# Two-layer transformer trunk with mixed attention, memory cross-attention and feed-forward blocks

A Trainium2 kernel in raw Bass, and a series of changes to it. Each change is traced through the code, then its result is given.

The sync engine streams weights in pairs of tiles into four `raw` slots, and the tensor engine multiplies each tile with activations that are kept as a high part and a remainder. The scalar engine copies high parts (`heads`, counted by `split_hi`) and the vector engine subtracts them to form remainders (`rests`, counted by `split_lo`), both from transposes that the tensor engine leaves in PSUM. While a weight group streams, each of the tensor, scalar and vector engines can advance a `side` generator that prepares operands, norms and attention between tiles. The gpsimd queue loads the small rows and the gains of the later norms. Every order between engines comes from explicit semaphore counts such as `hi_ready`, `tile_used`, `xturn_done` and `small_loaded`.

## The inputs

The reference program's inputs, by name, type and shape:

~~~text
x: float32 [1, 256, 2048]
mem: float32 [1, 256, 2048]
mem_norm: float32 [2048]
mem_wkv: float32 [2048, 1024]
norms: float32 [2, 6, 2048]
xattn_wq: float32 [2, 2048, 512]
xattn_wo: float32 [2, 512, 2048]
ffn_w1: float32 [2, 2048, 8192]
ffn_w2: float32 [2, 8192, 2048]
ab_w_in: float32 [1, 2048, 6152]
ab_w_out: float32 [1, 2048, 2048]
fox_b_f: float32 [1, 8]
diff_lambda: float32 [1, 4, 128]
diff_subln: float32 [1, 256]
cd_w_in: float32 [1, 2048, 4160]
cd_w_out: float32 [1, 2048, 2048]
mla_q_norm: float32 [1, 512]
mla_kv_norm: float32 [1, 512]
mla_w_uq: float32 [1, 512, 1536]
mla_w_ukv: float32 [1, 512, 2048]
~~~

## The kernel

This version passes the check below. Parts that the changes do not touch are left out, as marked.

~~~python
from contextlib import ExitStack
import math
import numpy as np
import concourse.bass as bass
from concourse import mybir
F32 = mybir.dt.float32
F32R = mybir.dt.float32r
ALU = mybir.AluOpType
ACT = mybir.ActivationFunctionType
AX_X = mybir.AxisListType.X
P = 128
SEQ = 256
HALVES = SEQ // P
D = 2048
CH = D // P
FFN = 4 * D
BLOCKS = FFN // 1024
EPS = 1e-6
HD = 128
FOX_W = 1024
DIFF_HEADS = 4
MLA_ROPE = 64
MLA_QK = HD + MLA_ROPE
MEM_LEN = 256
XW = 512
SCALE = HD ** -0.5
MLA_SCALE = MLA_QK ** -0.5
LAM_INIT = 0.8 - 0.6 * math.exp(0.0)
MASKED = -1e36
RAW = 4
RING = 4
TILE = 1024
LEAD = 3
C_ID, C_TRI, C_ONE, C_DIST, C_MASK, C_COS, C_SIN, C_END = np.cumsum([0, 128, 128, 128, 384, 384, 64, 64]).tolist()
GROUPS = [
# ... lines 36 to 48 left out
OUT_GROUPS = ("abo0", "abo1", "cdo0", "cdo1", "xo00", "xo01", "xo10", "xo11")
FFN_GROUPS = 3 * BLOCKS
FFN_TILES = BLOCKS * (16 + 2 * 8)
# ... lines 52 to 72 left out
PLAN = plan_groups()
SPLITS = running([("mem", 8), ("a0", 8), ("o0a", 4), ("o0b", 4), ("x0", 8), ("xo0", 2), ("f0", 8), ("h0", 4 * BLOCKS),
                  ("a1", 8), ("c1", 4), ("o1a", 4), ("o1b", 4), ("x1", 8), ("xo1", 2), ("f1", 8), ("h1", 4 * BLOCKS)])
TURN_BANKS = [("gain", 1), ("mem_k", 2), ("cum", 1), ("fq", 4), ("fk", 4), ("dq", 4), ("dk", 4), ("xq0", 2),
              ("kpe", 1), ("mq", 4), ("kn0", 2), ("kn1", 2), ("qn", 4), ("qpe", 2), ("mk", 4), ("xq1", 2)]
TURNS = running(TURN_BANKS)
def turned_by(name):
    return int(dict(TURN_BANKS)[name] > 1), 1
TURNED_ACT = running([(n, turned_by(n)[0]) for n, _ in TURN_BANKS])
TURNED_DVE = running([(n, turned_by(n)[1]) for n, _ in TURN_BANKS])
UNITS = running([("fox", 8), ("diff", 8), ("x0", 4), ("mla", 8), ("moba", 8), ("x1", 4)])
NORMS = running([(n, 1) for n in ("mem", "a0", "sub", "pa0", "x0", "px0", "f0", "pf0",
                                  "a1", "c1", "pa1", "x1", "px1", "f1", "pf1")])
SQUARES = running([(n, 1) for n in ("mem", "a0", "sub", "x0", "f0", "a1", "c1", "x1", "f1")])
GAIN_COL = {"mem": 0, "a0": 16, "x0": 32, "f0": 48, "a1": 64, "x1": 80, "f1": 96, "q": 112, "kv": 116}
POST = {"pa0": (0, 1), "px0": (0, 3), "pf0": (0, 5), "pa1": (1, 1), "px1": (1, 3), "pf1": (1, 5)}
POST_AT = {n: i for i, n in enumerate(POST)}
BEFORE = {"x0": "pa0", "f0": "px0", "a1": "pf0", "x1": "pa1", "f1": "px1"}
SMALL_LOADS, GAIN_LOADS = 3, 4
FOX_FIRST, MLA_FIRST = 5, 2
NEXT_GROUP = {"mem": "mem", "x0": "xq0", "f0": "ffn0", "a1": "cqkv", "x1": "xq1", "f1": "ffn1"}
PIECES = 4
PREFILL = 3
def at(i, per, static):
    return static if i is None else i * per + static
class Mlp:
    TILES, SPLITS, ACT, DVE = 64, 8, 2, 10
# ... lines 100 to 104 left out
    def down(self, b, half):
        if b == 0:
            return self.g + 2 + half, self.t + 32 + 8 * half
        if b == BLOCKS - 1:
            return self.g + 3 * b + 1 + half, self.t + 32 * b + 16 + 8 * half
        return self.g + 3 * b + 2 + half, self.t + 32 * b + 32 + 8 * half
# ... lines 111 to 114 left out
def trunk(nc, x, mem, mem_norm, mem_wkv, norms, xattn_wq, xattn_wo, ffn_w1, ffn_w2, ab_w_in, ab_w_out,
          fox_b_f, diff_lambda, diff_subln, cd_w_in, cd_w_out, mla_q_norm, mla_kv_norm, mla_w_uq, mla_w_ukv,
          consts, out):
    AB, CD = ab_w_in[0], cd_w_in[0]
# ... lines 119 to 129 left out
    with ExitStack() as ctx:
        def sb(name, shape, dt=F32, own=ctx):
            return own.enter_context(nc.sbuf_tensor(name, shape, dt))
        def sem(name):
            return ctx.enter_context(nc.semaphore(name))
        PS = ctx.enter_context(nc.psum_tensor("PS", [P, 8, 512], F32))
# ... lines 136 to 196 left out
        sumsq_c = small[:, 168:172]
        newton = small[:, 128:136]
        seed = small[:, 136:144]
        lam_rows = prob[:, 0, :]
        cumT = prob[0:8, 1, 0:SEQ]
        key_cum = v_b[:, :, :].rearrange("p t (h k) -> p (t h) k", k=SEQ)
        x_loaded, ident_loaded, const_loaded, small_loaded, gain_rows_loaded = map(sem, ("x_loaded", "ident_loaded", "const_loaded", "small_loaded", "gain_rows_loaded"))
        mem_loaded = [sem(f"mem_loaded{p}") for p in range(PIECES)]
        raw_loaded = [sem(f"raw_loaded{s}") for s in range(RAW)]
        gain_loaded = sem("gain_loaded")
        hi_ready, lo_ready, tile_used = map(sem, ("hi_ready", "lo_ready", "tile_used"))
        evac_act, evac_dve = sem("evac_act"), sem("evac_dve")
        turn_done, turned_act, turned_dve = map(sem, ("turn_done", "turned_act", "turned_dve"))
        xturn_done, split_hi, split_lo = map(sem, ("xturn_done", "split_hi", "split_lo"))
        squares_act, var_ready, seed_ready, rstd_ready = map(
            sem, ("squares_act", "var_ready", "seed_ready", "rstd_ready"))
        resid_ready = sem("resid_ready")
        s_done, soft_ready, p_ready, pt_done, pt_ready, o_done, o_ready = map(
            sem, ("s_done", "soft_ready", "p_ready", "pt_done", "pt_ready", "o_done", "o_ready"))
        act_chain, dve_chain = sem("act_chain"), sem("dve_chain")
        gate_pe, gate_act, gate_dve = map(sem, ("gate_pe", "gate_act", "gate_dve"))
        key_cum_act, relu_act, relu_dve, lam_exp = map(sem, ("key_cum_act", "relu_act", "relu_dve", "lam_exp"))
        sub_scaled, rope_ready, lam_ready, out_stored = map(sem, ("sub_scaled", "rope_ready", "lam_ready", "out_stored"))
        y_zero, y_squares, y_gained = map(sem, ("y_zero", "y_squares", "y_gained"))
        def bank(index, c, t):
            return 4 * (index % 2) + 2 * t + c
# ... lines 223 to 230 left out
        def turns_evacuated(eng, name):
            eng.wait_ge(turned_act, TURNED_ACT[name] + turned_by(name)[0])
            eng.wait_ge(turned_dve, TURNED_DVE[name] + turned_by(name)[1])
        def split(eng, name, banks):
            eng.wait_ge(split_hi, SPLITS[name] + banks)
            eng.wait_ge(split_lo, SPLITS[name] + banks)
        def sums(index, t, width):
            first, parts = bank(index, 0, t), col_banks(width)
            if len(parts) == 1:
                return PS[:, first, 0:width]
            return PS[:, first:first + 2, 0:parts[0][1]]
        def like(to, width):
            n = len(col_banks(width))
            return to if n == 1 else to.rearrange("p (c w) -> p c w", c=n)
        def operand_bank(name, pair):
            return 4 * ((PLAN[NEXT_GROUP[name]]["index"] + 1) % 2) + pair % 4
        def chained(*sides):
# ... lines 248 to 285 left out
        def units(family, a=0, b=8):
            return [Unit(family, n) for n in range(a, b)]
        block = ctx.enter_context(nc.Block())
        @block.sync
        def _(sp):
            def piece(of, p):
                return of[:, :, p * D // PIECES:(p + 1) * D // PIECES]
            def load_mem(p):
                sp.dma_start(piece(rows, p), piece(mem[0].rearrange("(t p) d -> p t d", p=P), p)).then_inc(mem_loaded[p], 16)
            sp.dma_start(ident, consts[:, C_ID:C_TRI]).then_inc(ident_loaded, 16)
            prenorms = norms.rearrange("l (i two) (c p) -> (l i) two c p", two=2, p=P)[:, 0]
            gain_loads = [(gain_rows[0:16, :], mem_norm.rearrange("(c p) -> c p", p=P)),
                          (gain_rows[16:112, :], prenorms),
                          (gain_rows[112:116, :], mla_q_norm[0].rearrange("(c p) -> c p", p=P)),
                          (gain_rows[116:120, :], mla_kv_norm[0].rearrange("(c p) -> c p", p=P))]
            for to, source in gain_loads:
                sp.dma_start(to, source).then_inc(gain_rows_loaded, 16)
            load_mem(0)
            def load(i, dma, source, per, width):
                slot = dma % RAW
                if i is not None or dma >= RAW:
                    sp.wait_ge(hi_ready, at(i, Mlp.TILES, 2 * dma - 2 * RAW + 2))
                    sp.wait_ge(lo_ready, at(i, Mlp.TILES, 2 * dma - 2 * RAW + 2))
                sp.dma_start(raw[:, slot, 0:2 * per * width].rearrange("p (c w) -> p c w", w=width), source)\
                    .then_inc(raw_loaded[slot], 16)
            def load_group(name):
                g = PLAN[name]
                w, col = weights[name]
                height = 2 * g["per"] * P
                for n in range(g["tiles"] // 2):
                    if name == "mem" and 1 <= n < PIECES:
                        load_mem(n)
                    if name == "mem" and n == RAW:
                        sp.dma_start(const[:, C_TRI:C_END], consts[:, C_TRI:C_END]).then_inc(const_loaded, 16)
                        sp.dma_start(resid[:, :, :], x[0].rearrange("(t p) d -> p t d", p=P)).then_inc(x_loaded, 16)
                    source = w[n * height:(n + 1) * height, col:col + g["width"]].rearrange("(c p) w -> p c w", p=P)
                    load(None, g["tile"] // 2 + n, source, g["per"], g["width"])
            def load_up(l, i, b, tile):
                for n in range(8):
                    source = ffn_w1[l][2 * n * P:2 * (n + 1) * P, bass.ds(at(i, 2048, b * 1024), 1024)]
                    load(i, tile // 2 + n, source.rearrange("(c p) w -> p c w", p=P), 1, 1024)
            def load_down(l, i, b, tile):
                for half in range(2):
                    for n in range(4):
                        source = ffn_w2[l][bass.ds(at(i, 2048, b * 1024 + 2 * n * P), 2 * P), 1024 * half:1024 * (half + 1)]
                        load(i, tile // 2 + 4 * half + n, source.rearrange("(c p) w -> p c w", p=P), 1, 1024)
            for name, chunks, _, _ in GROUPS:
                if chunks is not None:
                    load_group(name)
                    continue
                l = int(name[3])
                m = Mlp(l)
                load_up(l, None, 0, m.up(0)[1])
                load_up(l, None, 1, m.up(1)[1])
                load_down(l, None, 0, m.down(0, 0)[1])
                with sp.Fori(0, (BLOCKS - 2) // 2) as i:
                    for b in (1, 2):
                        load_up(l, i, b + 1, m.up(b + 1)[1])
                        load_down(l, i, b, m.down(b, 0)[1])
                load_down(l, None, BLOCKS - 1, m.down(BLOCKS - 1, 0)[1])
            for p in range(PIECES):
                sp.wait_ge(resid_ready, 2 * PIECES * POST_AT["pf1"] + 2 * p + 2)
                sp.dma_start(piece(out[0].rearrange("(t p) d -> p t d", p=P), p), piece(resid, p)).then_inc(out_stored, 16)
            sp.wait_ge(out_stored, 16 * PIECES)
        @block.gpsimd
        def _(pool):
            pool.wait_ge(mem_loaded[0], 16)
            for to, source in ((b_f, fox_b_f[0:1, :].to_broadcast([P, 8])),
                               (subln[:, :], diff_subln[0:1, :].to_broadcast([P, 2 * HD])),
                               (lam_rows, diff_lambda.rearrange("a b d -> a (b d)").to_broadcast([P, 4 * HD]))):
                pool.dma_start(to, source).then_inc(small_loaded, 16)
            for name, (l, i) in POST.items():
                if name[1] == "a":
                    pool.wait_ge(o_done, UNITS["diff" if l == 0 else "moba"] + 8)
                else:
                    pool.wait_ge(resid_ready, 2 * PIECES * POST_AT[name])
                pool.dma_start(gain_row[:, :], norms[l, i:i + 1, :].to_broadcast([P, D])).then_inc(gain_loaded, 16)
        @block.scalar
        def _(act):
            chain = [0]
            def link(ins):
                chain[0] += 1
                ins.then_inc(act_chain, 1)
                act.wait_ge(act_chain, chain[0])
            def stream(i, tile, count, cols, side=iter(()), done=0):
                for k in range(tile + done, tile + count):
                    if k % 2 == 0:
# ... lines 373 to 379 left out
                for _ in side:
                    pass
            def stream_group(name, side=iter(()), first=0, count=None, done=0):
                g = PLAN[name]
                stream(None, g["tile"] + first, count or g["tiles"], g["per"] * g["width"], side, done)
            def prefill(name, first=0):
                if name.startswith("ffn"):
                    stream(None, PLAN[name]["tile"], PREFILL, TILE)
                else:
                    stream_group(name, first=first, count=PREFILL)
# ... lines 390 to 394 left out
            def turned(name, to, side):
                n = dict(TURN_BANKS)[name] // 2
                act.wait_ge(turn_done, TURNS[name] + n)
                nc.scalar.activation(to[:, 0:2 * n, :].rearrange("p (b c) s -> p b (c s)", c=2), PS[:, side:side + n, :], ACT.Copy)\
                    .then_inc(turned_act, 1)
            def heads(name, pair, b, to=x_hi, gain=None):
                act.wait_ge(xturn_done, SPLITS[name] + pair + 1)
                c = 2 * pair
                if gain is None:
                    nc.scalar.activation(to[:, c:c + 2, :].rearrange("p c s -> p (c s)"), PS[:, b, :], ACT.Copy).then_inc(split_hi, 1)
                    return
                nc.scalar.activation(to[:, c, :], PS[:, b, 0:SEQ], ACT.Copy, scale=gain_col[:, gain + c:gain + c + 1])
                nc.scalar.activation(to[:, c + 1, :], PS[:, b, SEQ:2 * SEQ], ACT.Copy,
                                     scale=gain_col[:, gain + c + 1:gain + c + 2]).then_inc(split_hi, 1)
            def rstd_seed(name, width=2):
                act.wait_ge(var_ready, NORMS[name] + 1)
                link(nc.scalar.activation(newton[:, 0:width], var[:, 0:width], ACT.Ln))
                nc.scalar.activation(seed[:, 0:width], newton[:, 0:width], ACT.Exp, scale=-0.5).then_inc(seed_ready, 1)
            def row_squares(source, scratch):
                for t in range(HALVES):
                    ins = nc.scalar.activation(scratch(t), source[:, t, :], ACT.Square, accum_out=sumsq_pre[:, t:t + 1])
                ins.then_inc(squares_act, 1)
            def side_operand(name):
                for pair in range(4, 8):
                    heads(name, pair, operand_bank(name, pair), gain=GAIN_COL[name])
                    yield
                row_squares(resid, lambda t: rows[:, t, :])
                yield
                rstd_seed(name)
                yield
                act.wait_ge(rstd_ready, NORMS[name] + 1)
            def handover(name):
                for pair in range(4):
                    heads(name, pair, operand_bank(name, pair), gain=GAIN_COL[name])
# ... lines 429 to 448 left out
            def squares_of(name, part, t):
                g = PLAN[name]
                finished(act, name)
                if t:
                    act.wait_ge(evac_dve, g["dve"] + 1)
                if part:
                    act.wait_ge(evac_act, g["act"] - 1 + t)
                nc.scalar.activation((logit, prob)[t][:, :, :], sums(g["index"], t, 1024), ACT.Square,
                                     accum_out=sumsq_post[:, 2 * part + t:2 * part + t + 1]).then_inc(evac_act, 1)
            def out_projection(names, norm, following):
                def side():
                    yield
                    for t in range(HALVES):
                        squares_of(names[0], 0, t)
                        yield
                stream_group(names[1], side())
                prefill(following)
                for t in range(HALVES):
                    squares_of(names[1], 1, t)
                rstd_seed(norm)
            def mixer_out(names, last_proj, family, o_names, sub, norm, following):
# ... lines 470 to 477 left out
                if sub:
                    act.wait_ge(o_ready, UNITS["diff"] + 8)
                    for h in range(DIFF_HEADS):
                        part = rows[:, 0, FOX_W + 256 * h:FOX_W + 256 * (h + 1)]
                        ins = nc.scalar.activation(x_hi[:, 8 + h, :], part, ACT.Square, accum_out=sumsq[:, h:h + 1])
                    ins.then_inc(squares_act, 1)
                    rstd_seed("sub", 8)
                for pair in range(4):
                    heads(o_names[1], pair, side + pair, x_hi[:, 8:16, :])
                stream_group(first, first=8, count=8, done=PREFILL)
                out_projection(names, norm, following)
            def cross(l):
                handover(f"x{l}")
                stream_group(f"xq{l}", side_operand(f"x{l}"), done=PREFILL)
                prefill(f"xo{l}0")
                evacuate(f"xq{l}", rows[:, 0, 1024:1536])
                turned(f"xq{l}", kT_a, 4)
                for _ in attend(units(f"x{l}", 0, 4), 0):
                    pass
                for pair in range(2):
                    heads(f"xo{l}", pair, pair)
                stream_group(f"xo{l}0", done=PREFILL)
                out_projection((f"xo{l}0", f"xo{l}1"), f"px{l}", f"ffn{l}")
            def mlp(l, following):
                m = Mlp(l)
                def hidden(i, b):
                    g, tile = m.up(b)
                    act.wait_ge(tile_used, at(i, Mlp.TILES, tile + 16))
                    if i is not None or b > 0:
                        act.wait_ge(xturn_done, at(i, Mlp.SPLITS, m.s + 4 * b))
                    part = like(rows[:, 0, 0:1024], 1024)
                    nc.scalar.activation(part, sums(g, 0, 1024), ACT.Relu, scale=rstd_pre[:, 0:1]).then_inc(relu_act, 1)
                    act.wait_ge(relu_act, at(i, Mlp.ACT, BLOCKS * l + b + 1))
                    nc.scalar.activation(part, part, ACT.Square).then_inc(evac_act, 1)
                    yield
                    yield
                    for n in range(4):
                        act.wait_ge(xturn_done, at(i, Mlp.SPLITS, m.s + 4 * b + n + 1))
                        nc.scalar.activation(h_hi[b % 2][:, 2 * n:2 * n + 2, :].rearrange("p c s -> p (c s)"),
                                             PS[:, bank(g, 0, 0) + n, :], ACT.Copy).then_inc(split_hi, 1)
                        yield
                def y_row_squares(half):
                    for t in range(HALVES):
                        act.wait_ge(evac_dve, m.y_dve(BLOCKS - 1, half) + t + 1)
                        ins = nc.scalar.activation(x_hi[:, 4 * t:4 * t + 4, :].rearrange("p c s -> p (c s)"),
                                                   y_acc[:, t, 1024 * half:1024 * (half + 1)], ACT.Square,
                                                   accum_out=sumsq_post[:, 2 * half + t:2 * half + t + 1])
                    ins.then_inc(y_squares, 1)
                def side_last():
                    yield
                    yield
                    y_row_squares(0)
                    yield
                def up(i, b, side=iter(()), done=0):
                    stream(i, m.up(b)[1], 16, 1024, side, done)
                def down(i, b, half, side=iter(())):
                    stream(i, m.down(b, half)[1], 8, 1024, side)
                handover(f"f{l}")
                up(None, 0, side_operand(f"f{l}"), PREFILL)
                up(None, 1, hidden(None, 0))
                down(None, 0, 0, hidden(None, 1))
                down(None, 0, 1)
                with act.Fori(0, (BLOCKS - 2) // 2) as i:
                    for b in (1, 2):
                        up(i, b + 1)
                        down(i, b, 0, hidden(i, b + 1))
                        down(i, b, 1)
                down(None, BLOCKS - 1, 0)
                down(None, BLOCKS - 1, 1, side_last())
                if following:
                    prefill(following)
                y_row_squares(1)
                rstd_seed(f"pf{l}")
            act.wait_ge(turned_dve, TURNED_DVE["gain"] + 1)
            for pair in range(2):
                heads("mem", pair, operand_bank("mem", pair), gain=GAIN_COL["mem"])
            prefill("mem")
            def side_first():
                for pair in range(2, 8):
                    heads("mem", pair, operand_bank("mem", pair), gain=GAIN_COL["mem"])
                    if pair % 2:
                        yield
                for p in range(PIECES):
                    act.wait_ge(mem_loaded[p], 16)
                row_squares(rows, lambda t: (qT_a, kT_a)[t][:, :, :].rearrange("p h s -> p (h s)"))
                act.wait_ge(lam_ready, 1)
                nc.scalar.activation(lam[:, 2:4], lam[:, 0:2], ACT.Exp).then_inc(lam_exp, 1)
                yield
                rstd_seed("mem")
                yield
                for pair in range(8):
                    act.wait_ge(tile_used, 2 * pair + 2)
                    heads("a0", pair, operand_bank("mem", pair), gain=GAIN_COL["a0"])
                    yield
                act.wait_ge(rstd_ready, NORMS["mem"] + 1)
            stream_group("mem", side_first(), done=PREFILL)
            def side_memory():
                g = PLAN["mem"]
# ... lines 576 to 587 left out
                yield
                act.wait_ge(rstd_ready, NORMS["a0"] + 1)
            stream_group("fv", side_memory())
            def side_value(name, to):
# ... lines 592 to 628 left out
            stream_group("kpe", side_latent())
            def side_low_rank():
                evacuate("kpe", rows[:, 0, 1024:1088])
                yield
                evacuated(act, "kpe")
                for c in range(2):
                    ins = nc.scalar.activation(v_b[:, c, 0:512], rows[:, 0, 512 * c:512 * c + 512], ACT.Square,
                                               accum_out=sumsq_c[:, c:c + 1])
                ins.then_inc(squares_act, 1)
                yield
                rstd_seed("c1", 4)
                yield
                yield
                yield
                for pair in range(4):
                    heads("c1", pair, side_of("mq") + pair, c_hi, GAIN_COL["q"])
                    yield
                act.wait_ge(rstd_ready, NORMS["c1"] + 1)
            stream_group("mq", side_low_rank())
            stream_group("uq0", side_turn("mq", qT_b, "uq0"))
            def side_query(name, first):
                evacuate(name, rows[:, 0, first:first + 768], rstd_c[:, 0:1])
                yield
            stream_group("uq1", side_query("uq0", 0))
            stream_group("ukv0", side_query("uq1", 768))
# ... lines 654 to 682 left out
        def _(dve):
            chain = [0]
            def link(ins):
                chain[0] += 1
                ins.then_inc(dve_chain, 1)
                dve.wait_ge(dve_chain, chain[0])
            def stream(i, tile, count, cols, side=iter(()), done=0):
                for k in range(tile + done, tile + count):
                    dve.wait_ge(hi_ready, at(i, Mlp.TILES, k + 1))
# ... lines 692 to 695 left out
                for _ in side:
                    pass
            def stream_group(name, side=iter(()), first=0, count=None, done=0):
                g = PLAN[name]
                stream(None, g["tile"] + first, count or g["tiles"], g["per"] * g["width"], side, done)
            def prefill(name, first=0):
                if name.startswith("ffn"):
                    stream(None, PLAN[name]["tile"], PREFILL, TILE)
                else:
                    stream_group(name, first=first, count=PREFILL)
# ... lines 706 to 710 left out
            def turned(name, to, side):
# ... lines 712 to 714 left out
                nc.vector.tensor_copy(to[:, 2 * n:2 * banks, :].rearrange("p (b c) s -> p b (c s)", c=2), PS[:, side + n:side + banks, :])\
                    .then_inc(turned_dve, 1)
            def rests(name, pair, b, hi=x_hi, lo=x_lo, gain=None):
                dve.wait_ge(split_hi, SPLITS[name] + pair + 1)
                c = 2 * pair
                if gain is None:
                    nc.vector.tensor_tensor(lo[:, c:c + 2, :].rearrange("p c s -> p (c s)"), PS[:, b, :],
                                            hi[:, c:c + 2, :].rearrange("p c s -> p (c s)").bitcast(F32), ALU.subtract)\
                        .then_inc(split_lo, 1)
                    return
                nc.vector.scalar_tensor_tensor(out=lo[:, c, :], in0=PS[:, b, 0:SEQ], scalar=gain_col[:, gain + c:gain + c + 1],
                                               in1=hi[:, c, :].bitcast(F32), op0=ALU.mult, op1=ALU.subtract)
                nc.vector.scalar_tensor_tensor(out=lo[:, c + 1, :], in0=PS[:, b, SEQ:2 * SEQ],
                                               scalar=gain_col[:, gain + c + 1:gain + c + 2],
                                               in1=hi[:, c + 1, :].bitcast(F32), op0=ALU.mult, op1=ALU.subtract)\
                    .then_inc(split_lo, 1)
            def squares(scratch, source, to):
                return nc.vector.tensor_tensor_reduce(scratch, source, source, 1.0, 0.0, ALU.mult, ALU.add, to)
            def refine(name, width, to):
                dve.wait_ge(seed_ready, NORMS[name] + 1)
                v, y, w = var[:, 0:width], seed[:, 0:width], newton[:, 0:width]
                link(nc.vector.tensor_tensor(w, y, y, ALU.mult))
                link(nc.vector.tensor_tensor(w, w, v, ALU.mult))
                link(nc.vector.tensor_scalar(w, w, -0.5, 1.5, ALU.mult, ALU.add))
                nc.vector.tensor_tensor(to, w, y, ALU.mult).then_inc(rstd_ready, 1)
                dve.wait_ge(rstd_ready, NORMS[name] + 1)
            def row_rstd(name, width, length, source, to):
                dve.wait_ge(squares_act, SQUARES[name] + 1)
                nc.vector.tensor_scalar(var[:, 0:width], source, 1.0 / length, EPS, ALU.mult, ALU.add).then_inc(var_ready, 1)
                refine(name, width, to)
            def post_rstd(name):
                nc.vector.scalar_tensor_tensor(out=var[:, 0:2], in0=sumsq_post[:, 2:4], scalar=1.0 / D, in1=post_base[:, :],
                                               op0=ALU.mult, op1=ALU.add).then_inc(var_ready, 1)
                refine(name, 2, rstd_post[:, :])
            def post_first():
# ... lines 750 to 757 left out
            def side_operand(name):
                for pair in range(4, 8):
                    rests(name, pair, operand_bank(name, pair), gain=GAIN_COL[name])
                    yield
                yield
                row_rstd(name, 2, D, sumsq_pre[:, :], rstd_pre[:, :])
                yield
            def handover(name):
                update((0, 1))
                for pair in range(4):
                    rests(name, pair, operand_bank(name, pair), gain=GAIN_COL[name])
                update((2, 3))
            def attend(us, side):
                for s in range(len(us) + 2):
                    if s < len(us):
                        a = us[s]
                        S, L = PS[:, side + a.u % 2, 0:a.cols], logit[:, a.u % 2, 0:a.cols]
# ... lines 775 to 793 left out
                    if s >= 2:
# ... lines 795 to 801 left out
                        for t in range(HALVES):
                            O = PS[:, side + 3, t * a.dv:(t + 1) * a.dv]
# ... lines 804 to 809 left out
                    yield
            def gained(name, part, norm):
                g = PLAN[name]
                finished(dve, name)
                dve.wait_ge(gain_loaded, 16 * (POST_AT[norm] + 1))
                cols = slice(1024 * part, 1024 * (part + 1))
                for t in (1, 0):
                    if t == 0:
                        dve.wait_ge(evac_act, g["act"] + 1)
                    nc.vector.tensor_tensor(like(rows[:, t, cols], 1024), sums(g["index"], t, 1024), like(gain_row[:, cols], 1024),
                                            ALU.mult).then_inc(evac_dve, 1)
            def out_projection(names, norm, following):
                def side():
                    yield
                    gained(names[0], 0, norm)
                    yield
                    yield
                    dve.wait_ge(evac_act, PLAN[names[0]]["act"] + 2)
                    post_first()
                stream_group(names[1], side())
                prefill(following)
                gained(names[1], 1, norm)
                dve.wait_ge(evac_act, PLAN[names[1]]["act"] + 2)
                post_rstd(norm)
            def mixer_out(names, last_proj, family, o_names, sub, norm, following):
                first = names[0]
                prefill(first)
                evacuate(last_proj, v_b[:, 1, :])
                side = side_of(first)
                for pair in range(4):
# ... lines 840 to 851 left out
                            ins = nc.vector.scalar_tensor_tensor(out=part, in0=part, scalar=rstd_sub[:, 4 * t + h:4 * t + h + 1],
                                                                 in1=subln[:, :], op0=ALU.mult, op1=ALU.mult)
                    ins.then_inc(sub_scaled, 1)
                for pair in range(4):
                    rests(o_names[1], pair, side + pair, x_hi[:, 8:16, :], x_lo[:, 8:16, :])
                stream_group(first, first=8, count=8, done=PREFILL)
                out_projection(names, norm, following)
            def cross(l):
                handover(f"x{l}")
                stream_group(f"xq{l}", side_operand(f"x{l}"), done=PREFILL)
                prefill(f"xo{l}0")
                evacuate(f"xq{l}", rows[:, 1, 1024:1536])
                turned(f"xq{l}", kT_a, 4)
                for _ in attend(units(f"x{l}", 0, 4), 0):
                    pass
                for pair in range(2):
                    rests(f"xo{l}", pair, pair)
                stream_group(f"xo{l}0", done=PREFILL)
                out_projection((f"xo{l}0", f"xo{l}1"), f"px{l}", f"ffn{l}")
            def mlp(l, following):
                m = Mlp(l)
                def hidden(i, b):
                    g, tile = m.up(b)
                    dve.wait_ge(tile_used, at(i, Mlp.TILES, tile + 16))
                    if i is not None or b > 0:
                        dve.wait_ge(xturn_done, at(i, Mlp.SPLITS, m.s + 4 * b))
                    part = like(rows[:, 1, 0:1024], 1024)
                    nc.vector.tensor_scalar(part, sums(g, 1, 1024), rstd_pre[:, 1:2], 0.0, ALU.mult, ALU.max).then_inc(relu_dve, 1)
                    dve.wait_ge(relu_dve, at(i, Mlp.ACT, BLOCKS * l + b + 1))
                    nc.vector.tensor_tensor(part, part, part, ALU.mult).then_inc(evac_dve, 1)
                    yield
                    yield
                    for n in range(4):
                        dve.wait_ge(split_hi, at(i, Mlp.SPLITS, m.s + 4 * b + n + 1))
                        nc.vector.tensor_tensor(h_lo[b % 2][:, 2 * n:2 * n + 2, :].rearrange("p c s -> p (c s)"),
                                                PS[:, bank(g, 0, 0) + n, :],
                                                h_hi[b % 2][:, 2 * n:2 * n + 2, :].rearrange("p c s -> p (c s)").bitcast(F32),
                                                ALU.subtract).then_inc(split_lo, 1)
                        yield
# ... lines 891 to 904 left out
                def side_last():
# ... lines 906 to 911 left out
                    yield
                def up(i, b, side=iter(()), done=0):
                    stream(i, m.up(b)[1], 16, 1024, side, done)
                def down(i, b, half, side=iter(())):
                    stream(i, m.down(b, half)[1], 8, 1024, side)
# ... lines 917 to 938 left out
                dve.wait_ge(y_squares, 2 * l + 2)
                dve.wait_ge(y_gained, 4 * l + 4)
                post_rstd(f"pf{l}")
            dve.wait_ge(turn_done, TURNS["gain"] + 1)
            nc.vector.tensor_copy(gain_col[:, :], PS[:, 0, 0:120]).then_inc(turned_dve, 1)
            dve.wait_ge(turned_dve, TURNED_DVE["gain"] + 1)
            for pair in range(2):
                rests("mem", pair, operand_bank("mem", pair), gain=GAIN_COL["mem"])
            prefill("mem")
            def side_first():
                for pair in range(2, 8):
                    rests("mem", pair, operand_bank("mem", pair), gain=GAIN_COL["mem"])
                    if pair == 6:
                        dve.wait_ge(small_loaded, 16 * SMALL_LOADS)
                        for n in range(2):
                            ins = nc.vector.tensor_tensor_reduce(logit[:, 0, n * HD:(n + 1) * HD], lam_rows[:, 2 * n * HD:(2 * n + 1) * HD],
                                                                 lam_rows[:, (2 * n + 1) * HD:(2 * n + 2) * HD], 1.0, 0.0, ALU.mult,
                                                                 ALU.add, lam[:, n:n + 1])
                        ins.then_inc(lam_ready, 1)
                        nc.vector.tensor_scalar(subln[:, :], subln[:, :], 1.0 - LAM_INIT, None, ALU.mult)
                    if pair % 2:
                        yield
                yield
                row_rstd("mem", 2, D, sumsq_pre[:, :], rstd_pre[:, :])
                dve.wait_ge(lam_exp, 1)
                link(nc.vector.tensor_tensor(lam[:, 4:5], lam[:, 3:4], lam[:, 2:3], ALU.subtract))
                link(nc.vector.tensor_scalar(lam[:, 4:5], lam[:, 4:5], -LAM_INIT, None, ALU.add))
                yield
                for pair in range(8):
                    rests("a0", pair, operand_bank("mem", pair), gain=GAIN_COL["a0"])
                    yield
            stream_group("mem", side_first(), done=PREFILL)
            def side_memory():
                g = PLAN["mem"]
# ... lines 973 to 1034 left out
            stream_group("kpe", side_latent())
            def rotate(source, to, t, heads, done):
                c = cos[:, t:t + 1, :].to_broadcast([P, heads, 32])
                s = sin[:, t:t + 1, :].to_broadcast([P, heads, 32])
# ... lines 1039 to 1113 left out
        def _(pe):
# ... lines 1115 to 1134 left out
            def stream_group(name, side=iter(()), operand=None, first=0, count=None, hi=x_hi, lo=x_lo):
                g = PLAN[name]
                products(None, g["tile"] + first, count or g["tiles"], g["index"], g["per"], g["width"], g["chunks"],
                         hi, lo, operand, first * g["per"], side)
# ... lines 1139 to 1153 left out
            def turn_pair(name, pair, source):
                turn_bank(operand_bank(name, pair), source, (2 * pair, 2 * pair + 1)).then_inc(xturn_done, 1)
            def resid_chunk(j, t):
                return resid[:, t, j * P:(j + 1) * P]
            def updated(name, pair):
                pe.wait_ge(resid_ready, 2 * PIECES * POST_AT[BEFORE[name]] + 2 * (pair // 2) + 2)
            def handover(name):
                for pair in range(4):
                    updated(name, pair)
                    turn_pair(name, pair, resid_chunk)
            def side_operand(name):
                for pair in range(4, 8):
                    updated(name, pair)
                    split(pe, name, pair - 3)
                    turn_pair(name, pair, resid_chunk)
                    yield
            def attend(us, side):
                for s in range(len(us) + 2):
                    if s < len(us):
# ... lines 1173 to 1175 left out
                        for t, col, keys in a.parts:
                            S = PS[:, side + a.u % 2, col:col + keys]
# ... lines 1178 to 1227 left out
            def cross(l):
                handover(f"x{l}")
                evacuated(pe, "abo0" if l == 0 else "cdo0")
                stream_group(f"xq{l}", side_operand(f"x{l}"), operand_of(f"x{l}"))
                evacuated(pe, f"xq{l}")
                turn(f"xq{l}", row_chunk(1024), 4)
                turns_evacuated(pe, f"xq{l}")
                for _ in attend(units(f"x{l}", 0, 4), 0):
                    pass
                pe.wait_ge(o_ready, UNITS[f"x{l}"] + 4)
                for c in (0, 2):
                    turn_bank(c // 2, row_chunk(0), (c, c + 1)).then_inc(xturn_done, 1)
                stream_group(f"xo{l}0", operand=operand_of(f"xo{l}"))
                stream_group(f"xo{l}1")
            def mlp(l):
                m = Mlp(l)
                def hidden(i, b):
                    yield
                    pe.wait_ge(evac_act, at(i, Mlp.ACT, m.a + b + 1))
                    pe.wait_ge(evac_dve, at(i, Mlp.DVE, m.hid_dve(b) + 1))
                    for n in range(4):
                        turn_bank(bank(m.up(b)[0], 0, 0) + n, row_chunk(0), (2 * n, 2 * n + 1)).then_inc(xturn_done, 1)
                    yield
# ... lines 1251 to 1253 left out
                def down(i, b, half, side=iter(())):
                    g, tile = m.down(b, half)
                    products(i, tile, 8, g, 1, 1024, 8, h_hi[b % 2], h_lo[b % 2], None, 0, side)
# ... lines 1257 to 1275 left out
                        hidden_split(i, b + 1)
                        down(i, b, 1)
                sums_free(None, BLOCKS - 2, 0)
                down(None, BLOCKS - 1, 0)
                sums_free(None, BLOCKS - 2, 1)
                down(None, BLOCKS - 1, 1)
            pe.wait_ge(ident_loaded, 16)
            pe.wait_ge(gain_rows_loaded, 16 * GAIN_LOADS)
            nc.tensor.transpose(PS[:, 0, 0:120], gain_rows[:, :], ident[0:120, 0:120]).then_inc(turn_done, 1)
            def mem_pair(pair):
                pe.wait_ge(mem_loaded[pair // 2], 16)
                turn_pair("mem", pair, row_chunk(0))
            for pair in range(2):
                mem_pair(pair)
            def side_first():
                for pair in range(2, 8):
                    if pair >= 4:
                        split(pe, "mem", pair - 3)
                    mem_pair(pair)
                    if pair % 2:
                        yield
                yield
                yield
                pe.wait_ge(x_loaded, 16)
                pe.wait_ge(const_loaded, 16)
                for pair in range(8):
                    if pair < 4:
                        split(pe, "mem", pair + 5)
                    else:
                        split(pe, "a0", pair - 3)
                    turn_pair("mem", pair, resid_chunk)
                    yield
            pe.wait_ge(turned_dve, TURNED_DVE["gain"] + 1)
            stream_group("mem", side_first(), operand_of("mem"))
            split(pe, "a0", 8)
# ... lines 1311 to 1425 left out
_INS = ["x", "mem", "mem_norm", "mem_wkv", "norms", "xattn_wq", "xattn_wo", "ffn_w1", "ffn_w2", "ab_w_in", "ab_w_out",
        "fox_b_f", "diff_lambda", "diff_subln", "cd_w_in", "cd_w_out", "mla_q_norm", "mla_kv_norm", "mla_w_uq", "mla_w_ukv"]
def kernel(**inputs):
# ... lines 1429 to 1433 left out
    for name in _INS + ["consts"]:
        a = np.ascontiguousarray(inputs[name]) if name != "consts" else shape_constants()
        arrays[f"in_{name}_dram"] = a
        args.append(nc.dram_tensor(f"in_{name}_dram", a.shape, _mybir.dt.from_np(a.dtype), kind="ExternalInput").ap())
    args.append(nc.dram_tensor("out_0_dram", (1, SEQ, D), F32, kind="ExternalOutput").ap())
# ... lines 1439 to 1442 left out
~~~

## The check

Each version is built for the chip and then run in the instruction-level simulator with its race detector on. The run must end, and the outputs must be finite and agree with the reference within bounds. A version can fail by a data race (a PSUM bank conflict among them), a semaphore race, a deadlock, NaN or inf, wrong values, a read of memory that it has not written, or a refusal by the build. The simulator fills memory that was never written with NaN and refuses most reads of bytes that still belong to an earlier tile.

## Change 1, to the kernel above

~~~diff
--- before.py
+++ after.py
@@ -293,13 +293,6 @@
             def load_mem(p):
                 sp.dma_start(piece(rows, p), piece(mem[0].rearrange("(t p) d -> p t d", p=P), p)).then_inc(mem_loaded[p], 16)
             sp.dma_start(ident, consts[:, C_ID:C_TRI]).then_inc(ident_loaded, 16)
-            prenorms = norms.rearrange("l (i two) (c p) -> (l i) two c p", two=2, p=P)[:, 0]
-            gain_loads = [(gain_rows[0:16, :], mem_norm.rearrange("(c p) -> c p", p=P)),
-                          (gain_rows[16:112, :], prenorms),
-                          (gain_rows[112:116, :], mla_q_norm[0].rearrange("(c p) -> c p", p=P)),
-                          (gain_rows[116:120, :], mla_kv_norm[0].rearrange("(c p) -> c p", p=P))]
-            for to, source in gain_loads:
-                sp.dma_start(to, source).then_inc(gain_rows_loaded, 16)
             load_mem(0)
             def load(i, dma, source, per, width):
                 slot = dma % RAW
@@ -349,7 +342,6 @@
             sp.wait_ge(out_stored, 16 * PIECES)
         @block.gpsimd
         def _(pool):
-            pool.wait_ge(mem_loaded[0], 16)
             for to, source in ((b_f, fox_b_f[0:1, :].to_broadcast([P, 8])),
                                (subln[:, :], diff_subln[0:1, :].to_broadcast([P, 2 * HD])),
                                (lam_rows, diff_lambda.rearrange("a b d -> a (b d)").to_broadcast([P, 4 * HD]))):
@@ -548,15 +540,20 @@
                     prefill(following)
                 y_row_squares(1)
                 rstd_seed(f"pf{l}")
+            prenorms = norms.rearrange("l (i two) (c p) -> (l i) two c p", two=2, p=P)[:, 0]
+            gain_loads = [(gain_rows[0:16, :], mem_norm.rearrange("(c p) -> c p", p=P)),
+                          (gain_rows[16:112, :], prenorms),
+                          (gain_rows[112:116, :], mla_q_norm[0].rearrange("(c p) -> c p", p=P)),
+                          (gain_rows[116:120, :], mla_kv_norm[0].rearrange("(c p) -> c p", p=P))]
+            for to, source in gain_loads:
+                act.dma_start(to, source).then_inc(gain_rows_loaded, 16)
             act.wait_ge(turned_dve, TURNED_DVE["gain"] + 1)
-            for pair in range(2):
-                heads("mem", pair, operand_bank("mem", pair), gain=GAIN_COL["mem"])
+            handover("mem")
             prefill("mem")
             def side_first():
-                for pair in range(2, 8):
+                for pair in range(4, 8):
                     heads("mem", pair, operand_bank("mem", pair), gain=GAIN_COL["mem"])
-                    if pair % 2:
-                        yield
+                    yield
                 for p in range(PIECES):
                     act.wait_ge(mem_loaded[p], 16)
                 row_squares(rows, lambda t: (qT_a, kT_a)[t][:, :, :].rearrange("p h s -> p (h s)"))
@@ -564,7 +561,6 @@
                 nc.scalar.activation(lam[:, 2:4], lam[:, 0:2], ACT.Exp).then_inc(lam_exp, 1)
                 yield
                 rstd_seed("mem")
-                yield
                 for pair in range(8):
                     act.wait_ge(tile_used, 2 * pair + 2)
                     heads("a0", pair, operand_bank("mem", pair), gain=GAIN_COL["a0"])
@@ -942,11 +938,11 @@
             dve.wait_ge(turn_done, TURNS["gain"] + 1)
             nc.vector.tensor_copy(gain_col[:, :], PS[:, 0, 0:120]).then_inc(turned_dve, 1)
             dve.wait_ge(turned_dve, TURNED_DVE["gain"] + 1)
-            for pair in range(2):
+            for pair in range(4):
                 rests("mem", pair, operand_bank("mem", pair), gain=GAIN_COL["mem"])
             prefill("mem")
             def side_first():
-                for pair in range(2, 8):
+                for pair in range(4, 8):
                     rests("mem", pair, operand_bank("mem", pair), gain=GAIN_COL["mem"])
                     if pair == 6:
                         dve.wait_ge(small_loaded, 16 * SMALL_LOADS)
@@ -956,14 +952,12 @@
                                                                  ALU.add, lam[:, n:n + 1])
                         ins.then_inc(lam_ready, 1)
                         nc.vector.tensor_scalar(subln[:, :], subln[:, :], 1.0 - LAM_INIT, None, ALU.mult)
-                    if pair % 2:
-                        yield
+                    yield
                 yield
                 row_rstd("mem", 2, D, sumsq_pre[:, :], rstd_pre[:, :])
                 dve.wait_ge(lam_exp, 1)
                 link(nc.vector.tensor_tensor(lam[:, 4:5], lam[:, 3:4], lam[:, 2:3], ALU.subtract))
                 link(nc.vector.tensor_scalar(lam[:, 4:5], lam[:, 4:5], -LAM_INIT, None, ALU.add))
-                yield
                 for pair in range(8):
                     rests("a0", pair, operand_bank("mem", pair), gain=GAIN_COL["a0"])
                     yield
@@ -1285,16 +1279,13 @@
             def mem_pair(pair):
                 pe.wait_ge(mem_loaded[pair // 2], 16)
                 turn_pair("mem", pair, row_chunk(0))
-            for pair in range(2):
+            for pair in range(4):
                 mem_pair(pair)
             def side_first():
-                for pair in range(2, 8):
-                    if pair >= 4:
-                        split(pe, "mem", pair - 3)
+                for pair in range(4, 8):
+                    split(pe, "mem", pair - 3)
                     mem_pair(pair)
-                    if pair % 2:
-                        yield
-                yield
+                    yield
                 yield
                 pe.wait_ge(x_loaded, 16)
                 pe.wait_ge(const_loaded, 16)
~~~

The gain-row loads move from the sync queue to the scalar queue, gpsimd's opening wait on `mem_loaded[0]` goes, and four memory pairs instead of two are prepared before `prefill("mem")`, with the `side_first` yields regrouped. Two things are to be checked: whether the waits of the three regrouped `side_first` generators can always be met, and whether `lam_rows`, `b_f` and `subln` may be written from the kernel's start.

After `PREFILL`, the scalar and vector engines stream tiles 3 to 15 of `mem`, one step of `side_first` each. All three generators now have five yields ahead of their first `a0` pair: four for pairs 4 to 7 and one more. Scalar `a0` pair n thus follows tile 8 + n, and its `tile_used` wait asks for tile 2n + 1; for n = 7 both are 15. `lam_ready` comes from the vector step of pair 6, ahead of the scalar step that awaits it, and `row_rstd` and `rstd_seed("mem")` share the sixth step. The tensor engine's `split` waits ask for `mem` pairs 0 to 3, then for `mem` pairs 4 to 7 and `a0` pairs 0 to 3, and the other two engines split each of these before `prefill("mem")` or in an earlier step. The four `act.dma_start` calls precede the scalar engine's `turned_dve` wait and add the 64 that the transpose awaits. These waits can be met.

The removed wait counted a transfer into `rows`, while `lam_rows` is `prob[:, 0, :]`. The vector engine reads `lam_rows` and scales `subln` after 48 on `small_loaded`, which is all three loads, `b_f` included. `squares_of`, which rewrites `prob`, follows the scalar engine's `lam_ready` wait. The early writes are ordered.

Verdict: it passes the check.

Result: the version passed the check.

## Change 2, to the kernel above

~~~diff
--- before.py
+++ after.py
@@ -349,7 +349,7 @@
             sp.wait_ge(out_stored, 16 * PIECES)
         @block.gpsimd
         def _(pool):
-            pool.wait_ge(mem_loaded[0], 16)
+            pool.wait_ge(mem_loaded[PIECES - 1], 16)
             for to, source in ((b_f, fox_b_f[0:1, :].to_broadcast([P, 8])),
                                (subln[:, :], diff_subln[0:1, :].to_broadcast([P, 2 * HD])),
                                (lam_rows, diff_lambda.rearrange("a b d -> a (b d)").to_broadcast([P, 4 * HD]))):
@@ -946,7 +946,7 @@
                 rests("mem", pair, operand_bank("mem", pair), gain=GAIN_COL["mem"])
             prefill("mem")
             def side_first():
-                for pair in range(2, 8):
+                for pair in range(4, 8):
                     rests("mem", pair, operand_bank("mem", pair), gain=GAIN_COL["mem"])
                     if pair == 6:
                         dve.wait_ge(small_loaded, 16 * SMALL_LOADS)
@@ -956,8 +956,7 @@
                                                                  ALU.add, lam[:, n:n + 1])
                         ins.then_inc(lam_ready, 1)
                         nc.vector.tensor_scalar(subln[:, :], subln[:, :], 1.0 - LAM_INIT, None, ALU.mult)
-                    if pair % 2:
-                        yield
+                    yield
                 yield
                 row_rstd("mem", 2, D, sumsq_pre[:, :], rstd_pre[:, :])
                 dve.wait_ge(lam_exp, 1)
~~~

The gpsimd opening wait moves to `mem_loaded[PIECES - 1]`, and the vector engine's `side_first` starts at pair 4 and yields after every pair, its loop before `prefill("mem")` still covering two pairs. Two things are to be checked: whether `rests` covers all eight memory pairs, so that `x_lo` and `split_lo` are complete, and whether the vector engine's yields stay compatible with the scalar and tensor engines' waits.

`rests` takes pairs 0 and 1 in the loop before `prefill("mem")` and pairs 4 to 7 in `side_first`. Pair p writes chunks 2p and 2p + 1 of `x_lo`, so chunks 4 to 7 are left unwritten, while the scalar engine's `heads` still covers all eight pairs of `x_hi`. `split_lo` only counts: pairs 0, 1, 4 and 5 carry it to 4, the most that the tensor engine's `split(pe, "mem", pair - 3)` asks for. The tensor engine streams `mem` with `lo=x_lo`, so it multiplies chunks 4 to 7 of `x_lo` before anything has filled them.

`row_rstd` now follows five yields, whereas the scalar engine's `rstd_seed("mem")` follows four. At one step per tile, the scalar engine awaits `var_ready` after tile 7, while the vector engine must first get `hi_ready` of 9 for tile 8. That circle is a second fault. Tiles 4 to 7 are split ahead of it and use the missing chunks, so the read of unwritten `x_lo` is met first.

Verdict: it reads memory that it has not written, or goes out of bounds.

Result: the version read memory that it had not written, or went out of bounds.

~~~text
RuntimeError: Attempt to read data for sbuf tensor x_lo (id: 8) accessed memory that's uninitialized
~~~

## Change 3, to the kernel above

~~~diff
--- before.py
+++ after.py
@@ -349,7 +349,7 @@
             sp.wait_ge(out_stored, 16 * PIECES)
         @block.gpsimd
         def _(pool):
-            pool.wait_ge(mem_loaded[0], 16)
+            pool.wait_ge(mem_loaded[PIECES - 1], 16)
             for to, source in ((b_f, fox_b_f[0:1, :].to_broadcast([P, 8])),
                                (subln[:, :], diff_subln[0:1, :].to_broadcast([P, 2 * HD])),
                                (lam_rows, diff_lambda.rearrange("a b d -> a (b d)").to_broadcast([P, 4 * HD]))):
@@ -564,7 +564,6 @@
                 nc.scalar.activation(lam[:, 2:4], lam[:, 0:2], ACT.Exp).then_inc(lam_exp, 1)
                 yield
                 rstd_seed("mem")
-                yield
                 for pair in range(8):
                     act.wait_ge(tile_used, 2 * pair + 2)
                     heads("a0", pair, operand_bank("mem", pair), gain=GAIN_COL["a0"])
~~~

The gpsimd opening wait moves to `mem_loaded[PIECES - 1]`, and the scalar engine's `side_first` loses the yield between `rstd_seed("mem")` and the `a0` pairs. Two things are to be checked: whether the scalar engine's `tile_used` and `xturn_done` waits, now reached one step earlier, can be met by tiles already streamed, and whether the last memory piece loads without depending on `small_loaded`.

`stream_group("mem", side_first(), done=PREFILL)` covers tiles 3 to 15, thirteen tiles with one step each. With the yield there were thirteen steps up to the last `a0` pair: three for memory pairs, one for the squares, one for `rstd_seed("mem")`, eight for `a0`. Now `rstd_seed("mem")` shares a step with pair 0, and pair n follows tile 7 + n. Its wait `act.wait_ge(tile_used, 2 * pair + 2)` needs tile 2n + 1. For n = 6 both are 13; for n = 7 the engine stands after tile 14 and needs tile 15.

The scalar queue is strict FIFO, as the Trainium skill's page "PSUM — Partial Sum Buffer" states, so tile 15 is not split behind this wait and `hi_ready` stays at 15. The vector engine needs 16 for tile 15 and the tensor engine needs that tile split, so `tile_used` stays at 15 while the scalar engine waits for 16. The circle is closed.

`load_mem(3)` is issued at `n` of 3, when every `dma` so far is below `RAW` and no `load` has waited. That place holds, but the kernel deadlocks.

Verdict: it deadlocks.

Result: the version deadlocked.

~~~text
DeadlockException: Deadlock detected!
simulate(): machine quiescent with 17 timeline(s) still parked — deadlock:
  core 0 I-1345: parked on SemWait { wait: SyncWait { sync_type: semaphore, id: 135, ant_name: Some("o_done"), wait_mode: sem_ge_imm, wait_value: Some(16), wait_reg: None }, receive_overhead_ns: 8 }
  core 0 I-1458: parked on SemWait { wait: SyncWait { sync_type: semaphore, id: 116, ant_name: Some("tile_used"), wait_mode: sem_ge_imm, wait_value: Some(16), wait_reg: None }, receive_overhead_ns: 4 }
  core 0 I-4003: parked on SemWait { wait: SyncWait { sync_type: semaphore, id: 114, ant_name: Some("hi_ready"), wait_mode: sem_ge_imm, wait_value: Some(16), wait_reg: None }, receive_overhead_ns: 7 }
[cut]
~~~

## Change 4, to the kernel above

~~~diff
--- before.py
+++ after.py
@@ -349,7 +349,7 @@
             sp.wait_ge(out_stored, 16 * PIECES)
         @block.gpsimd
         def _(pool):
-            pool.wait_ge(mem_loaded[0], 16)
+            pool.wait_ge(mem_loaded[PIECES - 1], 16)
             for to, source in ((b_f, fox_b_f[0:1, :].to_broadcast([P, 8])),
                                (subln[:, :], diff_subln[0:1, :].to_broadcast([P, 2 * HD])),
                                (lam_rows, diff_lambda.rearrange("a b d -> a (b d)").to_broadcast([P, 4 * HD]))):
~~~

The gpsimd queue now waits for the last memory piece, `mem_loaded[PIECES - 1]`, instead of the first before issuing its small loads. Two things are to be checked: whether the sync engine reaches `load_mem(PIECES - 1)` without waiting on anything that depends on `small_loaded`, and whether `b_f`, `subln` and `lam_rows` still land before their readers use them.

`load_mem(3)` is issued in `load_group` at `n` of 3, under `if name == "mem" and 1 <= n < PIECES:`. Ahead of it the sync queue holds the `ident` load, four gain loads, pieces 0 to 2 and weight loads 0 to 2. With `i` of `None`, as in `load_group`, `load` waits on `hi_ready` and `lo_ready` only when `dma >= RAW`, from the fifth load on. Each piece has its own semaphore, so one transfer brings `mem_loaded[3]` to 16. The sync engine gets there without any wait, and so without `small_loaded`.

The gpsimd queue then issues its three loads, 48 on `small_loaded`, before its first `o_done` wait. The vector engine waits for `16 * SMALL_LOADS`, also 48, in the step of pair 6, before it reads `lam_rows` and scales `subln`. The count of 48 includes `b_f`, so whatever the vector engine does later follows all three landings. The scalar engine follows them through `act.wait_ge(lam_ready, 1)`, which the vector engine raises after that wait. The readers stay ordered.

Verdict: it passes the check.

Result: the version passed the check.
